# A change to a kernel

A Trainium2 kernel in Tile. Each change is traced through the code before it is run; then its result is given, and at the end why.

## The inputs

From the reference program:

~~~python
D_MODEL = 1024
BATCH = 1
SEQ = 512
DEPTH = 1
N_META = 16
CONV_WIDTH = D_MODEL
CONV_KERNEL = 31
RWKV_HEAD = 64
RWKV_HEADS = D_MODEL // RWKV_HEAD
RWKV_WIDTH = RWKV_HEADS * RWKV_HEAD
DECAY_LORA = 64
ICLR_LORA = 64
GATE_LORA = 160
D_FF = 2816
FFN_KERNEL = 3
ALPHA = (2.0 * DEPTH) ** 0.25
BETA = (8.0 * DEPTH) ** -0.25
LN_EPS = 1e-5
GN_EPS = 64e-5
N_RWKV_COLS = 3 * RWKV_WIDTH + DECAY_LORA + ICLR_LORA + GATE_LORA
N_IN = 2 * CONV_WIDTH + N_RWKV_COLS + 2 * D_MODEL
kernel_name = "hybrid_conformer_rwkv7_gated_deepnorm"
_first_inputs = setup_inputs
_narrow_inputs = setup_inputs
~~~

The reference program's inputs, by name, type and shape:

~~~text
x: float32 [1, 512, 1024]
meta_tokens: float32 [16, 1024]
ln_in_g: float32 [1024]
ln_in_b: float32 [1024]
w_in: float32 [1, 1024, 7456]
b_gate: float32 [1, 2048]
conv_dw: float32 [1, 31, 1024]
conv_dw_b: float32 [1, 1024]
conv_ln_g: float32 [1, 1024]
conv_ln_b: float32 [1, 1024]
w_conv_out: float32 [1, 1024, 1024]
rwkv_mu: float32 [1, 3360]
w0: float32 [1, 1024]
w_decay_up: float32 [1, 64, 1024]
a0: float32 [1, 1024]
a_up: float32 [1, 64, 1024]
g_up: float32 [1, 160, 1024]
k_k: float32 [1, 1024]
k_a: float32 [1, 1024]
r_k: float32 [1, 16, 64]
lnx_g: float32 [1, 1024]
lnx_b: float32 [1, 1024]
w_rwkv_out: float32 [1, 1024, 1024]
w_o: float32 [1, 1024, 1024]
ln1_g: float32 [1, 1024]
ln1_b: float32 [1, 1024]
ffn_up: float32 [1, 1024, 5632]
ffn_dw: float32 [1, 3, 5632]
ffn_down: float32 [1, 2816, 1024]
ln2_g: float32 [1, 1024]
ln2_b: float32 [1, 1024]
~~~

## The kernel

This version passes the check below. Parts that the changes do not touch are left out, as marked.

~~~python
from contextlib import ExitStack
import numpy as np
import concourse.bass as bass
import concourse.tile as tile
from concourse import mybir
from concourse.masks import make_identity
from concourse._compat import with_exitstack
F32 = mybir.dt.float32
F32R = mybir.dt.float32r
AF = mybir.ActivationFunctionType
ALU = mybir.AluOpType
PSUM = bass.MemoryType.PSUM
DRAM = bass.MemoryType.DRAM
P = 128
D = 1024
NK = D // P
SEQ = 512
NMETA = 16
T = SEQ + NMETA
HD = 64
NH = 16
NCH = 9
OFF = 64 - NMETA
DFF = 2816
NF = DFF // P
KC = 31
Q0 = 14
NQ = T - Q0
HALF = ((0, 272), (272, 528))
QH = ((14, 272), (272, 528))
C_RW = 2048
C_R, C_K, C_V = C_RW, C_RW + 1024, C_RW + 2048
C_LORA = C_RW + 3072
C_GA = C_LORA + 288
C_GB = C_GA + 1024
ALPHA = 2.0 ** 0.25
LN_EPS = 1e-5
GN_EPS = 64e-5
EXPM05 = float(np.exp(-0.5))
BACK = 3000
GATES = (2, 2, 2)
UPW = 4
@with_exitstack
def hybrid_block(ctx: ExitStack, tc: tile.TileContext, a, out, dbg=None):
    nc = tc.nc
    V, S, G, TE = nc.vector, nc.scalar, nc.gpsimd, nc.tensor
    def dump(name, ap):
        if dbg is not None and name in dbg:
            nc.sync.dma_start(out=dbg[name], in_=ap)
    def pool(stack, name, side, **kw):
        return stack.enter_context(tc.tile_pool(name=name, bufs=1, side=side, reuse_waits="tile", **kw))
    front = tc.high_priority
    def back():
        return tc.high_priority(offset=-BACK)
    def behind(ins, first, why):
        tc.add_manual_dep(ins.ins, first.ins.name, mybir.DependencyInfo(mybir.DependencyClass.NoSync,
                                                                mybir.DependencyReason.DATA), reason=why)
    cp = pool(ctx, "const", "left")
    dr = ctx.enter_context(tc.tile_pool(name="scratch", bufs=1, space=DRAM))
    ctx_w, ctx_h, ctx_ps = ExitStack(), ExitStack(), ExitStack()
    wp = pool(ctx_w, "weights", "left")
    hp = pool(ctx_h, "hpool", "left")
    psp = pool(ctx_ps, "ps", "left", space=PSUM)
    def bank(tag, bufs):
        return psp.tile([P, 512], F32, name="ps_" + tag, tag=tag, bufs=bufs)
    gbank = lambda: bank("g", 3)
    xbank = lambda: bank("x", 2)
    abank = lambda: bank("a", 2)
    mbank = lambda: bank("m", 1)
    ident = cp.tile([P, P], F32, name="ident")
    make_identity(nc, ident)
    eps_ln = cp.tile([P, 1], F32, name="eps_ln")
    G.memset(eps_ln, LN_EPS)
    eps_gn = cp.tile([P, 1], F32, name="eps_gn")
    G.memset(eps_gn, GN_EPS)
    ones_d = cp.tile([P, P], F32, name="ones_d")
    G.memset(ones_d, 1.0 / D)
    bones = cp.tile([P, P], F32, name="bones")
# ... lines 79 to 81 left out
    e2 = cp.tile([P, 2], F32, name="e2")
# ... lines 83 to 85 left out
    cmask = cp.tile([P, P], F32, name="cmask")
    G.memset(cmask, 1.0)
    for r0 in (0, 64):
        G.affine_select(out=cmask[r0:r0 + 64, 0:64], in_=cmask[r0:r0 + 64, 0:64], pattern=[[1, 64]],
                        compare_op=ALU.is_gt, fill=0.0, base=0, channel_multiplier=-1)
        G.affine_select(out=cmask[r0:r0 + 64, 64:128], in_=cmask[r0:r0 + 64, 64:128], pattern=[[1, 64]],
                        compare_op=ALU.is_ge, fill=0.0, base=0, channel_multiplier=-1)
    smask = cp.tile([P, NCH, 65], F32, name="smask")
    G.memset(smask, 1.0)
    G.memset(smask[:, :, 0:1], 0.0)
    w0_init = cp.tile([64, 16], F32, name="w0_init")
    V.tensor_tensor(out=w0_init, in0=ident[0:64, 0:16], in1=ident[0:64, 16:32], op=ALU.add)
    V.tensor_tensor(out=w0_init, in0=w0_init, in1=ident[0:64, 32:48], op=ALU.add)
    V.tensor_tensor(out=w0_init, in0=w0_init, in1=ident[0:64, 48:64], op=ALU.add)
    prm = cp.tile([P, 128 + 27 + 31 * 8 + 3 * 44], F32, name="prm")
    names = ["ln_in_g", "ln_in_b", "w0", "a0", "k_k", "k_a", "r_k", "lnx_g", "lnx_b", "conv_dw_b",
             "conv_ln_g", "conv_ln_b", "ln1_g", "ln1_b"]
    col = {n: 8 * i for i, n in enumerate(names)}
    C_BG, C_MU, C_CW, C_FW = 112, 128, 155, 155 + 248
    hhi = hp.tile([P, NK, T], F32R, name="hhi")
    hlo = hp.tile([P, NK, T], F32R, name="hlo")
    def pcol(c, j=0, n=1):
        return prm[:, c + j:c + j + n]
    def par(name, j):
        return prm[:, col[name] + j:col[name] + j + 1]
    def split(dst_hi, dst_lo, src, hi_engine="s"):
        if hi_engine == "s":
            S.copy(out=dst_hi, in_=src)
        else:
            V.tensor_copy(out=dst_hi, in_=src)
        V.tensor_tensor(out=dst_lo, in0=src, in1=dst_hi.bitcast(F32), op=ALU.subtract)
    def wload(dram, c0, nk=NK, wpool=None, tag="w", bufs=2):
        wpool = wpool or wp
        with front():
            raw = wpool.tile([P, nk, P], F32, name=tag + "r", tag=tag + "r", bufs=2)
            nc.sync.dma_start(out=raw, in_=dram[:, c0:c0 + P].rearrange("(k p) n -> p k n", p=P))
            hi = wpool.tile([P, nk, P], F32R, name=tag + "h", tag=tag + "h", bufs=bufs)
            lo = wpool.tile([P, nk, P], F32R, name=tag + "l", tag=tag + "l", bufs=bufs)
            split(hi, lo, raw)
        return hi, lo
    def gemm(ps, w, xh, xl, sl, nk=NK):
        wh, wl = w
        for k in range(nk):
            TE.matmul(ps, wh[:, k, :], xh(k, sl), start=(k == 0), stop=False)
            TE.matmul(ps, wl[:, k, :], xh(k, sl), start=False, stop=False)
            TE.matmul(ps, wh[:, k, :], xl(k, sl), start=False, stop=(k == nk - 1))
    hh = lambda k, sl: hhi[:, k, sl]
    hl = lambda k, sl: hlo[:, k, sl]
    w_in = a["w_in"][0]
    with tc.tile_pool(name="start", bufs=1, side="right", reuse_waits="tile") as st:
        xt = []
        for i in range(5):
            n = NMETA if i == 0 else P
            x_t = st.tile([P, D], F32, name=f"x_t{i}")
            src = a["meta_tokens"] if i == 0 else a["x"][0, (i - 1) * P:i * P, :]
            nc.sync.dma_start(out=x_t[:n], in_=src)
            xt.append((x_t, n))
        rows = [st.tile([P, P], F32, name=f"prow{i}") for i in range(6)]
        for n, c in col.items():
            src = a[n].rearrange("(r p) -> r p", p=P) if len(a[n].shape) == 1 else \
                (a[n][0].rearrange("(r q) n -> r (q n)", q=2) if n == "r_k" else
                 a[n][0].rearrange("(r p) -> r p", p=P))
            G.dma_start(out=rows[0][c:c + 8, :], in_=src)
        G.dma_start(out=rows[0][112:128, :], in_=a["b_gate"][0].rearrange("(r p) -> r p", p=P))
        mu = a["rwkv_mu"][0]
        G.memset(rows[1], 0.0)
        G.dma_start(out=rows[1][0:26, :], in_=mu[0:3328].rearrange("(r p) -> r p", p=P))
        G.dma_start(out=rows[1][26:27, 0:32], in_=mu[3328:3360].rearrange("(r p) -> r p", p=32))
        cw = a["conv_dw"][0].rearrange("j (c p) -> (j c) p", p=P)
        G.dma_start(out=rows[2], in_=cw[0:128])
        G.dma_start(out=rows[3][0:120, :], in_=cw[128:248])
        fw = a["ffn_dw"][0].rearrange("j (c p) -> (j c) p", p=P)
        G.dma_start(out=rows[4][0:88, :], in_=fw[0:88])
        G.dma_start(out=rows[5][0:44, :], in_=fw[88:132])
        c0 = 0
        for r, n in zip(rows, (128, 27, 128, 120, 88, 44)):
            pt = mbank()
            TE.transpose(pt[:, 0:n], r[0:n, :], ident[0:n, 0:n])
            V.tensor_copy(out=prm[:, c0:c0 + n], in_=pt[:, 0:n])
            c0 += n
        for x_t, n in xt:
            stt = st.tile([P, 2, 6], F32, name="stt", bufs=2)
            for i in range(2):
                V.bn_stats(out=stt[:n, i, :], in_=x_t[:n, 512 * i:512 * i + 512])
            mv = st.tile([P, 2], F32, name="mv", bufs=2)
            V.bn_aggr(out=mv[:n], in_=stt[:n])
            rs = st.tile([P, 1], F32, name="rs", bufs=2)
            S.activation(out=rs[:n], in_=mv[:n, 1:2], func=AF.Sqrt, bias=eps_ln[:n])
            V.reciprocal(out=rs[:n], in_=rs[:n])
            V.tensor_scalar(out=x_t[:n], in0=x_t[:n], scalar1=mv[:n, 0:1], scalar2=rs[:n],
                            op0=ALU.subtract, op1=ALU.mult)
        for hf, (t0, t1) in enumerate(HALF):
            for c in range(NK):
                pt = gbank()
                cols = 0
                for x_t, n in (xt[0:3] if hf == 0 else xt[3:5]):
                    TE.transpose(pt[:, cols:cols + n], x_t[0:n, c * P:(c + 1) * P], ident[0:n, 0:n])
                    cols += n
                hf_t = st.tile([P, 272], F32, name="hf_t", bufs=3)
                S.activation(out=hf_t[:, :cols], in_=pt[:, :cols], func=AF.Identity,
                             scale=par("ln_in_g", c), bias=par("ln_in_b", c))
                split(hhi[:, c, t0:t1], hlo[:, c, t0:t1], hf_t[:, :cols], "v")
        dump("hhi", hhi.bitcast(F32))
        dump("hlo", hlo.bitcast(F32))
    drv = cp.tile([P, 8 * 7 + 27 + 248 + 16], F32, name="drv")
    D_NKK, D_HKK, D_HKA, D_FKA, D_HW0, D_HA0 = (8 * i for i in range(6))
    D_OMU, D_HCW, D_HBG = 56, 83, 331
    def dcol(c, j=0, n=1):
        return drv[:, c + j:c + j + n]
    def derive(dst, src, n, mul, add=0.0):
        V.tensor_scalar(out=drv[:, dst:dst + n], in0=prm[:, src:src + n], scalar1=mul, scalar2=add,
                        op0=ALU.mult, op1=ALU.add)
    derive(D_OMU, C_MU, 27, -1.0, 1.0)
    derive(D_NKK, col["k_k"], 8, -1.0)
    derive(D_HKK, col["k_k"], 8, 0.5)
    derive(D_HKA, col["k_a"], 8, 0.5)
    derive(D_FKA, col["k_a"], 8, -0.5, 1.0)
    derive(D_HW0, col["w0"], 8, 0.5)
    derive(D_HA0, col["a0"], 8, 0.5)
# ... lines 205 to 208 left out
    ra = pool(ctx_a1, "proj", "right")
    c_dr = dr.tile([NK, P, NQ], F32, name="c_dr")
    o_dr = dr.tile([NK, P, NQ], F32, name="o_dr")
    g_dr = dr.tile([2 * NK, P, NQ], F32, name="g_dr")
    ya_dr = dr.tile([NK, P, NQ], F32, name="ya_dr")
    def shifted_gemm(dst, off, w, mi, rows=P):
        G.memset(dst[:, 0:off + 1], 0.0)
        for t0, t1 in HALF:
# ... lines 217 to 226 left out
    lx = ra.tile([P, T], F32, name="lx")
    lg0 = sp.tile([P, T], F32, name="lg0")
    lg1 = sp.tile([32, T], F32, name="lg1")
    for i, (dst, rows_) in enumerate(((lx, P), (lg0, P), (lg1, 32))):
        shifted_gemm(dst, 0, wload(w_in, C_LORA + P * i), 24 + i, rows_)
    S.activation(out=lx[0:64, :], in_=lx[0:64, :], func=AF.Tanh)
    for t_ in (lg0, lg1):
        S.activation(out=t_, in_=t_, func=AF.Tanh, scale=0.5)
        V.tensor_scalar(out=t_, in0=t_, scalar1=0.5, scalar2=0.5, op0=ALU.mult, op1=ALU.add)
    def rkv(p):
        k = ra.tile([P, OFF + T], F32, name="k", bufs=2)
        v = ra.tile([P, 64 + OFF + T], F32, name="v", bufs=2)
        r = ra.tile([P, OFF + T], F32, name="r", bufs=2)
        for i, (dst, c, off) in enumerate(((k, C_K, OFF), (v, C_V, OFF + 64), (r, C_R, OFF))):
            shifted_gemm(dst, off, wload(w_in, c + P * p), p + (8, 16, 0)[i])
        return r, k, v
    def prep(p, r, k, v):
        wup = ra.tile([P, P], F32, name="wup", bufs=2)
        nc.sync.dma_start(out=wup[0:64, :], in_=a["w_decay_up"][0, :, P * p:P * p + P])
        nc.sync.dma_start(out=wup[64:128, :], in_=a["a_up"][0, :, P * p:P * p + P])
        E = ra.tile([P, NCH, 65], F32, name="E")
        cum = ra.tile([P, NCH, 65], F32, name="cum")
        Ei = ra.tile([P, NCH, 65], F32, name="Ei")
        th = ra.tile([P, OFF + T], F32, name="th")
        G.memset(E, 0.0)
        G.memset(th[:, 0:OFF], 0.0)
        for hf, (t0, t1) in enumerate(HALF):
# ... lines 254 to 268 left out
        V.tensor_scalar(out=E[:, :, 1:65], in0=E[:, :, 1:65], scalar1=-0.5 * EXPM05, scalar2=-0.5 * EXPM05,
                        op0=ALU.mult, op1=ALU.add)
        V.tensor_tensor_scan(out=cum.rearrange("p c t -> p (c t)"), data0=smask.rearrange("p c t -> p (c t)"),
                             data1=E.rearrange("p c t -> p (c t)"), initial=0.0, op0=ALU.mult, op1=ALU.add)
        S.activation(out=E, in_=cum, func=AF.Exp)
        S.activation(out=Ei, in_=cum, func=AF.Exp, scale=-1.0)
        lc = sp.tile([P, NCH], F32, name="lc", bufs=4)
        V.tensor_copy(out=lc, in_=E[:, :, 64])
        AR = sp.tile([P, NCH, P], F32, name="AR", bufs=2)
        BK = ra.tile([P, NCH, P], F32, name="BK", bufs=1)
        c3 = lambda x: x.rearrange("p (c t) -> p c t", t=64)
        r3, k3, th3 = c3(r), c3(k), c3(th)
        V.scalar_tensor_tensor(out=AR[:, :, 0:64], in0=k3, scalar=dcol(D_NKK, p), in1=E[:, :, 0:64],
                               op0=ALU.mult, op1=ALU.mult)
        V.tensor_tensor(out=AR[:, :, 64:128], in0=r3, in1=E[:, :, 1:65], op=ALU.mult)
        V.scalar_tensor_tensor(out=BK[:, :, 0:64], in0=th3, scalar=1.0, in1=k3, op0=ALU.add, op1=ALU.mult)
        V.scalar_tensor_tensor(out=BK[:, :, 0:64], in0=BK[:, :, 0:64], scalar=dcol(D_HKK, p),
                               in1=Ei[:, :, 1:65], op0=ALU.mult, op1=ALU.mult)
        sq = ra.tile([P, OFF + T], F32, name="sq", tag="tmp", bufs=2)
        S.activation(out=sq, in_=k, func=AF.Square, scale=par("k_k", p))
        S.activation(out=th, in_=th, func=AF.Identity, scale=dcol(D_HKA, p), bias=dcol(D_FKA, p))
        V.tensor_tensor(out=BK[:, :, 64:128], in0=k3, in1=th3, op=ALU.mult)
        rk = ra.tile([P, OFF + T], F32, name="rk", tag="tmp", bufs=2)
        V.scalar_tensor_tensor(out=c3(rk), in0=r3, scalar=par("r_k", p), in1=BK[:, :, 64:128],
                               op0=ALU.mult, op1=ALU.mult)
        V.tensor_tensor(out=BK[:, :, 64:128], in0=BK[:, :, 64:128], in1=Ei[:, :, 1:65], op=ALU.mult)
# ... lines 295 to 298 left out
        nsc = ra.tile([P, NCH, 2], F32, name="nsc", bufs=2)
        G.memset(nsc[64:128], 1.0)
        V.tensor_scalar(out=nsc[0:64, 0, :], in0=pm[0:64, 0:2], scalar1=1e-24, scalar2=None, op0=ALU.max)
        V.tensor_scalar(out=nsc[0:64, 1:9:2, :], in0=pm[0:64, 2:10].rearrange("p (c h) -> p c h", h=2),
                        scalar1=1e-24, scalar2=None, op0=ALU.max)
        V.tensor_scalar(out=nsc[0:64, 2:9:2, :], in0=pm[64:128, 2:10].rearrange("p (c h) -> p c h", h=2),
                        scalar1=1e-24, scalar2=None, op0=ALU.max)
        V.reciprocal(out=nsc[0:64], in_=nsc[0:64])
        bv = sp.tile([P, NQ], F32, name="bv", bufs=4)
        for t0, t1 in QH:
# ... lines 309 to 313 left out
        Gt = sp.tile([P, 2, NCH, P], F32, name="Gt", bufs=2)
# ... lines 315 to 324 left out
        BT = sp.tile([P, NCH, P], F32, name="BT", bufs=2)
        UV = sp.tile([P, NCH, P], F32, name="UV", bufs=2)
        for c0, c1 in ((0, 1), (1, 5), (5, 9)):
# ... lines 328 to 340 left out
    a21 = sp.tile([P, 8, P], F32, name="a21")
    t22 = sp.tile([P, 8, P], F32, name="t22")
    G.memset(a21, 0.0)
    G.memset(t22, 0.0)
    def solve(prs):
        dA = dr.tile([32, 64, 64], F32, name="dA", bufs=2)
        dA0 = dr.tile([4, 16, 16], F32, name="dA0", bufs=2)
        dT = dr.tile([2, 32, 32, 32], F32, name="dT", bufs=2)
        dT0 = dr.tile([64, 16], F32, name="dT0", bufs=2)
# ... lines 350 to 354 left out
        L = sp.tile([P, 32, 32], F32, name="L")
        W = sp.tile([P, 16, 32], F32, name="W")
        L0 = sp.tile([64, 16, 16], F32, name="L0")
        W0 = sp.tile([64, 16], F32, name="W0")
        a21s = sp.tile([P, 8, 32], F32, name="a21s", tag="s22")
# ... lines 360 to 375 left out
        S.copy(out=W0, in_=w0_init)
# ... lines 377 to 379 left out
        tmp = sp.tile([P, 160], F32, name="stmp")
# ... lines 381 to 393 left out
        G.dma_start(out=dT0, in_=W0)
# ... lines 395 to 398 left out
        t11 = sp.tile([P, 8, 32], F32, name="t11")
        t22s = sp.tile([P, 8, 32], F32, name="t22s", tag="s22")
# ... lines 401 to 409 left out
        t11n = sp.tile([P, 8, 32], F32, name="t11n")
        V.transpose(out=t11n.rearrange("p u t -> p (u t)"), in_=t11.rearrange("p u t -> p (u t)"))
        for i in range(4):
            S.copy(out=t22[32 * i:32 * i + 32, :, 32 * i:32 * i + 32], in_=t22s[32 * i:32 * i + 32])
        pt = abank()
        for u in range(8):
            TE.matmul(pt[:, 32 * u:32 * u + 32], a21[:, u, :], t11n[:, u, :], start=True, stop=True)
        pp = sp.tile([P, 8, 32], F32, name="pp", tag="t11")
        S.copy(out=pp, in_=pt[:, 0:256].rearrange("p (u t) -> p u t", t=32))
# ... lines 419 to 424 left out
    def chain(prs):
        Y = sp.tile([P, 5, 2 * P], F32, name="Y")
        G.memset(Y[0:64, 0, :], 0.0)
        for pr in prs:
            pr["S"] = sp.tile([P, P], F32, name="S0", bufs=2)
            G.memset(pr["S"], 0.0)
        mm = lambda o, l, r, start: TE.matmul(o, l, r, start=start, stop=True, skip_group_check=True)
        for c in range(NCH):
            for i, pr in enumerate(prs):
                X = xbank()
                Gt, UV, St = pr["G"], pr["UV"], pr["S"]
                if c > 0:
                    TE.matmul(X[:, 0:P], pr["AR"][:, c, :], St, start=True, stop=False, skip_group_check=True)
                for h in range(2):
                    hs = slice(64 * h, 64 * h + 64)
                    mm(X[0:64, hs], Gt[64:128, h, c, 0:64], UV[64:128, c, hs], c == 0 and h == 0)
                R = sp.tile([64, P], F32, name="R", bufs=3)
                S.copy(out=R, in_=X[0:64, 0:P])
                for h in range(2):
                    hs = slice(64 * h, 64 * h + 64)
                    mm(X[0:64, P + 64 * h:P + 64 * h + 64], Gt[0:64, h, c, 0:64], R[:, hs], False)
                S.copy(out=UV[0:64, c, :], in_=X[0:64, P:2 * P])
                for h in range(2):
                    hs = slice(64 * h, 64 * h + 64)
                    mm(X[64:128, hs], Gt[:, h, c, 64:128], UV[:, c, hs], c == 0 and h == 0)
                y0 = 0 if c % 2 == 1 else 64
                if c < NCH - 1:
                    mm(X[:, 2 * P:3 * P], pr["BT"][:, c, :], UV[:, c, :], False)
                    if c > 0:
                        SL = sp.tile([P, P], F32, name="SL", bufs=2)
                        S.activation(out=SL, in_=St, func=AF.Copy, scale=pr["lc"][:, c:c + 1])
                    for h in range(2):
                        hs = slice(64 * h, 64 * h + 64)
                        xs = X[hs, 2 * P + 64 * h:2 * P + 64 * h + 64]
                        if c > 0:
                            V.scalar_tensor_tensor(out=St[hs, hs], in0=xs, scalar=pr["lc"][hs, c:c + 1],
                                                   in1=SL[hs, hs], op0=ALU.mult, op1=ALU.add)
                        else:
                            V.tensor_scalar(out=St[hs, hs], in0=xs, scalar1=pr["lc"][hs, c:c + 1], scalar2=None,
                                            op0=ALU.mult)
                S.copy(out=Y[y0:y0 + 64, (c + 1) // 2, P * i:P * i + P], in_=X[64:128, 0:P])
        return Y
    def finish(prs, Y):
        yv = Y.rearrange("p s (h n) -> p (s h) n", n=HD)
        ng = 5 * 4
        mean = sp.tile([P, ng], F32, name="gmean")
        V.tensor_reduce(out=mean, in_=yv, axis=mybir.AxisListType.X, op=ALU.add)
        V.tensor_scalar(out=mean, in0=mean, scalar1=1.0 / HD, scalar2=None, op0=ALU.mult)
        V.tensor_tensor(out=yv, in0=yv, in1=mean.unsqueeze(2).broadcast_to([P, ng, HD]), op=ALU.subtract)
        ysq = sp.tile([P, ng, HD], F32, name="ysq")
        S.activation(out=ysq, in_=yv, func=AF.Square)
        var = sp.tile([P, ng], F32, name="gvar")
        V.tensor_reduce(out=var, in_=ysq, axis=mybir.AxisListType.X, op=ALU.add)
        S.activation(out=var, in_=var, func=AF.Sqrt, scale=1.0 / HD, bias=eps_gn)
        V.reciprocal(out=var, in_=var)
        V.tensor_tensor(out=yv, in0=yv, in1=var.unsqueeze(2).broadcast_to([P, ng, HD]), op=ALU.mult)
        for i, pr in enumerate(prs):
            p = pr["p"]
            pt = abank()
            for s in range(1, 5):
                TE.transpose(pt[:, P * (s - 1):P * s], Y[:, s, P * i:P * i + P], ident)
            pm = mbank()
            TE.transpose(pm[:, 0:32], Y[96:128, 0, P * i:P * i + P], ident[96:128, 96:128])
            gup = sp.tile([P, 2, P], F32, name="gup", bufs=2)
            nc.sync.dma_start(out=gup[:, 0, :], in_=a["g_up"][0, 0:128, P * p:P * p + P])
            nc.sync.dma_start(out=gup[0:32, 1, :], in_=a["g_up"][0, 128:160, P * p:P * p + P])
            on = sp.tile([P, NQ], F32, name="on")
            S.activation(out=on[:, 0:2], in_=pm[:, 30:32], func=AF.Identity, scale=par("lnx_g", p),
                         bias=par("lnx_b", p))
            S.activation(out=on[:, 2:NQ], in_=pt, func=AF.Identity, scale=par("lnx_g", p), bias=par("lnx_b", p))
            V.tensor_tensor(out=on, in0=on, in1=pr["bv"], op=ALU.add)
            for t0, t1 in QH:
                pg = mbank()
                n = t1 - t0
                TE.matmul(pg[:, :n], gup[:, 0, :], lg0[:, t0:t1], start=True, stop=False)
                TE.matmul(pg[:, :n], gup[0:32, 1, :], lg1[:, t0:t1], start=False, stop=True)
                V.tensor_tensor(out=on[:, t0 - Q0:t1 - Q0], in0=pg[:, :n], in1=on[:, t0 - Q0:t1 - Q0], op=ALU.mult)
            nc.sync.dma_start(out=o_dr[p], in_=on)
    def glu_conv(j, after):
        w2 = wload(w_in, 1024 + P * j)
        w1 = wload(w_in, P * j)
        cpad = ra.tile([P, KC - 1 + T], F32, name="cpad", bufs=2)
        G.memset(cpad[:, 0:KC - 1], 0.0)
        sg = ra.tile([P, T], F32, name="sg", tag="tmp", bufs=2)
        for t0, t1 in HALF:
            n = t1 - t0
            pt = gbank()
            gemm(pt[:, :n], w2, hh, hl, slice(t0, t1))
            with front():
                S.activation(out=sg[:, t0:t1], in_=pt[:, :n], func=AF.Tanh, scale=0.5)
        for t0, t1 in HALF:
            n = t1 - t0
            pt = gbank()
            gemm(pt[:, :n], w1, hh, hl, slice(t0, t1))
            with front():
                V.scalar_tensor_tensor(out=cpad[:, KC - 1 + t0:KC - 1 + t1], in0=sg[:, t0:t1], scalar=1.0,
                                       in1=pt[:, :n], op0=ALU.add, op1=ALU.mult)
        with back():
            acc = ra.tile([P, NQ], F32, name="cacc", bufs=2)
            S.activation(out=acc, in_=cpad[:, Q0:Q0 + NQ], func=AF.Identity, scale=dcol(D_HCW, j),
                         bias=par("conv_dw_b", j))
            for i in range(1, KC):
                ins = V.scalar_tensor_tensor(out=acc, in0=cpad[:, Q0 + i:Q0 + i + NQ], scalar=dcol(D_HCW, 8 * i + j),
                                       in1=acc, op0=ALU.mult, op1=ALU.add)
                if i == 1:
                    behind(ins, after, "convolution behind the substitution")
            nc.sync.dma_start(out=c_dr[j], in_=acc)
    def gate(j):
        w = wload(w_in, C_GA + P * j)
        gt = sp.tile([P, NQ], F32, name="gt", bufs=2)
        for t0, t1 in QH:
            pt = gbank()
            n = t1 - t0
            gemm(pt[:, :n], w, hh, hl, slice(t0, t1))
            with front():
                S.activation(out=gt[:, t0 - Q0:t1 - Q0], in_=pt[:, :n], func=AF.Tanh, scale=0.5,
                             bias=dcol(D_HBG, j))
        nc.sync.dma_start(out=g_dr[j], in_=gt)
    qsl = [(slice(t0 - Q0, t1 - Q0), t1 - t0) for t0, t1 in QH]
    raw = {p: rkv(p) for p in (0, 1)}
    gates = list(range(16))
    for g in range(4):
        prs = [prep(p, *raw.pop(p)) for p in (2 * g, 2 * g + 1)]
        last = solve(prs)
        Y = chain(prs)
        finish(prs, Y)
        for j in (2 * g, 2 * g + 1):
# ... lines 552 to 562 left out
    zt = lambda dt, name: rb.tile([P, NQ], dt, name=name, tag="z", bufs=17)
    cs = []
    csum = rb.tile([P, NQ], F32, name="csum")
# ... lines 566 to 573 left out
    qsum = rb.tile([P, NQ], F32, name="qsum")
    rstd = rb.tile([P, NQ], F32, name="rstd")
# ... lines 576 to 582 left out
        S.activation(out=sq, in_=cs[j], func=AF.Square)
# ... lines 584 to 588 left out
        S.activation(out=rstd[:, sl], in_=pm[:, :n], func=AF.Sqrt, bias=eps_ln)
        V.reciprocal(out=rstd[:, sl], in_=rstd[:, sl])
    zh, zl = [], []
    for j in range(NK):
        V.tensor_tensor(out=cs[j], in0=cs[j], in1=rstd, op=ALU.mult)
        S.activation(out=cs[j], in_=cs[j], func=AF.Silu, scale=par("conv_ln_g", j), bias=par("conv_ln_b", j))
# ... lines 595 to 597 left out
    for j in range(NK):
        ga = rb.tile([P, NQ], F32, name="ga", bufs=2)
# ... lines 600 to 607 left out
        nc.sync.dma_start(out=ya_dr[j], in_=ga)
    ctx_b1.close()
    ctx_a2.close()
    ctx_b2, ctx_o, ctx_r = ExitStack(), ExitStack(), ExitStack()
    op = pool(ctx_o, "rout", "right")
    mp = pool(ctx_b2, "mix", "left")
    ot = lambda dt, name: op.tile([P, NQ], dt, name=name, tag="ot", bufs=16)
    yt = lambda dt, name: mp.tile([P, NQ], dt, name=name, tag="yt", bufs=16)
    oh, ol, yh, yl = [], [], [], []
    for j in range(NK):
        o_t = op.tile([P, NQ], F32, name="o_t", bufs=2)
# ... lines 619 to 622 left out
    for j in range(NK):
        gb_ = op.tile([P, NQ], F32, name="gb_", bufs=2)
        nc.sync.dma_start(out=gb_, in_=g_dr[8 + j])
        ya = op.tile([P, NQ], F32, name="ya", bufs=2)
# ... lines 627 to 630 left out
        for sl, n in qsl:
# ... lines 632 to 638 left out
            V.scalar_tensor_tensor(out=yl[j][:, sl], in0=ya[:, sl], scalar=0.5, in1=yh[j][:, sl].bitcast(F32),
                                   op0=ALU.mult, op1=ALU.subtract)
    ctx_o.close()
    rp = pool(ctx_r, "resid", "right")
    h1h = rp.tile([P, NK, NQ], F32R, name="h1h")
    h1l = rp.tile([P, NK, NQ], F32R, name="h1l")
    ctx_f = ExitStack()
    fw = pool(ctx_f, "upw", "right")
    for (t0, t1), (sl, n) in zip(QH, qsl):
        pm, pv = abank(), abank()
        xs = []
        for j in range(NK):
# ... lines 651 to 653 left out
            x1 = mp.tile([P, 258], F32, name="x1", tag="x1", bufs=10)[:, :n]
# ... lines 655 to 661 left out
        with front():
            for j in range(NK):
                V.tensor_tensor(out=xs[j], in0=xs[j], in1=pm[:, :n], op=ALU.subtract)
                sq = mp.tile([P, 258], F32, name="xsq", bufs=2)[:, :n]
                S.activation(out=sq, in_=xs[j], func=AF.Square)
                TE.matmul(pv[:, :n], ones_d, sq, start=(j == 0), stop=(j == NK - 1))
            rs1 = mp.tile([P, 258], F32, name="rs1")[:, :n]
# ... lines 669 to 674 left out
    dump("h1", h1h.bitcast(F32))
    fl = ExitStack()
    ctx_b2.close()
    ctx_h.close()
    ctx_w.close()
    fp = pool(fl, "ffn", "left")
    hidh = fp.tile([P, NF, SEQ], F32R, name="hidh")
    hidl = fp.tile([P, NF, SEQ], F32R, name="hidl")
    res = fp.tile([P, 4, D], F32, name="res")
    ctx_u = ExitStack()
    up = pool(ctx_u, "up", "left")
    def up_block(js):
        us = {}
        ws = [(j, i) for j in js for i in range(2)]
        wt = {x: wload(a["ffn_up"][0], DFF * x[1] + P * x[0], wpool=fw, tag="u", bufs=UPW) for x in ws}
        pu = {x: up.tile([P, NQ], F32, name="pu", bufs=UPW) for x in ws}
        for sl, n in qsl:
            for x in ws:
                pt = gbank()
                gemm(pt[:, :n], wt[x], lambda k, s: h1h[:, k, s], lambda k, s: h1l[:, k, s], sl)
                with front():
                    S.copy(out=pu[x][:, sl], in_=pt[:, :n])
        for j, i in ws:
            m = NF * i + j
            u = up.tile([P, SEQ], F32, name="u", bufs=3)
            p_ = pu[(j, i)]
            V.tensor_scalar(out=u, in0=p_[:, 0:SEQ], scalar1=pcol(C_FW, m), scalar2=None, op0=ALU.mult)
            for t in (1, 2):
                V.scalar_tensor_tensor(out=u, in0=p_[:, t:t + SEQ], scalar=pcol(C_FW, 44 * t + m), in1=u,
                                       op0=ALU.mult, op1=ALU.add)
            us[i] = u
            if i == 1:
                S.activation(out=us[1], in_=us[1], func=AF.Silu)
                V.tensor_tensor(out=us[0], in0=us[0], in1=us[1], op=ALU.mult)
                split(hidh[:, j, :], hidl[:, j, :], us[0])
    up_block([0, 1])
    for j in range(2, NF):
        up_block([j])
        if j < 2 + NK:
            c = j - 2
            h1 = up.tile([P, SEQ], F32, name="u", tag="u", bufs=3)
# ... lines 716 to 719 left out
            V.tensor_copy(out=res[:, :, P * c:P * c + P], in_=pt.rearrange("p (t x) -> p t x", x=P))
    ctx_u.close()
    ctx_f.close()
    ctx_r.close()
    ctx_ps.close()
    dn = pool(fl, "down", "right")
    psf = pool(fl, "psf", "left", space=PSUM)
    g2 = dn.tile([P, D], F32, name="g2")
    b2 = dn.tile([P, D], F32, name="b2")
    nc.sync.dma_start(out=g2, in_=a["ln2_g"][0].partition_broadcast(P))
    nc.sync.dma_start(out=b2, in_=a["ln2_b"][0].partition_broadcast(P))
    acc = [[psf.tile([P, 512], F32, name="psf", tag="f", bufs=8) for _ in range(2)] for _ in range(4)]
    wd = []
    for k in range(NF):
        with front():
            raw_w = dn.tile([P, D], F32, name="dwr", bufs=3)
            nc.sync.dma_start(out=raw_w, in_=a["ffn_down"][0, P * k:P * k + P, :])
            wh = dn.tile([P, D], F32R, name="dwh", bufs=4)
            wl = dn.tile([P, D], F32R, name="dwl", bufs=4)
            split(wh, wl, raw_w)
        wd.append((wh, wl))
    def down(k, t):
        ts = slice(P * t, P * t + P)
        for d in range(2):
            ds = slice(512 * d, 512 * d + 512)
            TE.matmul(acc[t][d], hidh[:, k, ts], wd[k][0][:, ds], start=(k == 0), stop=False)
            TE.matmul(acc[t][d], hidl[:, k, ts], wd[k][0][:, ds], start=False, stop=False)
            TE.matmul(acc[t][d], hidh[:, k, ts], wd[k][1][:, ds], start=False, stop=(k == NF - 1))
    for k in range(NF - 4):
        for t in range(4):
            down(k, t)
    for t in range(4):
        for k in range(NF - 4, NF):
            down(k, t)
        x2 = dn.tile([P, D], F32, name="x2", bufs=2)
        st2 = dn.tile([P, 2, 6], F32, name="st2", bufs=2)
        for d in range(2):
            ds = slice(512 * d, 512 * d + 512)
            V.scalar_tensor_tensor(out=x2[:, ds], in0=res[:, t, ds], scalar=ALPHA, in1=acc[t][d],
                                   op0=ALU.mult, op1=ALU.add)
            V.bn_stats(out=st2[:, d, :], in_=x2[:, ds])
        mv2 = dn.tile([P, 2], F32, name="mv2", bufs=2)
        V.bn_aggr(out=mv2, in_=st2)
        rs2 = dn.tile([P, 1], F32, name="rs2", bufs=2)
        S.activation(out=rs2, in_=mv2[:, 1:2], func=AF.Sqrt, bias=eps_ln)
        V.reciprocal(out=rs2, in_=rs2)
        V.tensor_scalar(out=x2, in0=x2, scalar1=mv2[:, 0:1], scalar2=rs2, op0=ALU.subtract, op1=ALU.mult)
        V.tensor_tensor(out=x2, in0=x2, in1=g2, op=ALU.mult)
        V.tensor_tensor(out=x2, in0=x2, in1=b2, op=ALU.add)
        nc.sync.dma_start(out=out[0, P * t:P * t + P, :], in_=x2)
    fl.close()
_INS = ["x", "meta_tokens", "ln_in_g", "ln_in_b", "w_in", "b_gate", "conv_dw", "conv_dw_b", "conv_ln_g",
        "conv_ln_b", "w_conv_out", "rwkv_mu", "w0", "w_decay_up", "a0", "a_up", "g_up", "k_k", "k_a", "r_k",
        "lnx_g", "lnx_b", "w_rwkv_out", "w_o", "ln1_g", "ln1_b", "ffn_up", "ffn_dw", "ffn_down", "ln2_g", "ln2_b"]
def kernel(**inputs):
    import concourse.bacc as bacc
# ... lines 776 to 778 left out
    for name in _INS:
        v = np.ascontiguousarray(inputs[name])
        arrays[f"in_{name}_dram"] = v
        aps[name] = nc.dram_tensor(f"in_{name}_dram", v.shape, mybir.dt.from_np(v.dtype), kind="ExternalInput").ap()
    out = nc.dram_tensor("out_0_dram", (1, SEQ, D), F32, kind="ExternalOutput").ap()
# ... lines 784 to 788 left out
~~~

## The check

Each version is built for the chip and then run in the instruction-level simulator with its race detector on. The run must end, and the outputs must be finite and agree with the reference within bounds. A version can fail by a data race, a semaphore race, a deadlock, NaN or inf, wrong values, a read of memory that it has not written, or a refusal by the build. The simulator fills memory that was never written with NaN and refuses most reads of bytes that still belong to an earlier tile. Tile gives a tile its slot at its first write; tiles of one tag take their slots in the order in which the code first writes them, while other ready work may be reordered; a deadlock over slots is found when the kernel is built.

## Change 1, to the kernel above

~~~diff
--- before.py
+++ after.py
@@ -38,8 +38,8 @@
 GN_EPS = 64e-5
 EXPM05 = float(np.exp(-0.5))
 BACK = 3000
-GATES = (2, 2, 2)
-UPW = 4
+GATES = (1, 1, 2)
+GLU = ((0, 1, 2), (3, 4, 5), (6, 7), ())
 @with_exitstack
 def hybrid_block(ctx: ExitStack, tc: tile.TileContext, a, out, dbg=None):
     nc = tc.nc
@@ -98,10 +98,10 @@
     V.tensor_tensor(out=w0_init, in0=w0_init, in1=ident[0:64, 32:48], op=ALU.add)
     V.tensor_tensor(out=w0_init, in0=w0_init, in1=ident[0:64, 48:64], op=ALU.add)
     prm = cp.tile([P, 128 + 27 + 31 * 8 + 3 * 44], F32, name="prm")
-    names = ["ln_in_g", "ln_in_b", "w0", "a0", "k_k", "k_a", "r_k", "lnx_g", "lnx_b", "conv_dw_b",
+    names = ["w0", "a0", "k_k", "k_a", "r_k", "lnx_g", "lnx_b", "conv_dw_b",
              "conv_ln_g", "conv_ln_b", "ln1_g", "ln1_b"]
-    col = {n: 8 * i for i, n in enumerate(names)}
-    C_BG, C_MU, C_CW, C_FW = 112, 128, 155, 155 + 248
+    col = {n: 43 + 8 * i for i, n in enumerate(names)}
+    C_MU, C_BG, C_CW, C_FW = 16, 139, 155, 155 + 248
     hhi = hp.tile([P, NK, T], F32R, name="hhi")
     hlo = hp.tile([P, NK, T], F32R, name="hlo")
     def pcol(c, j=0, n=1):
@@ -114,15 +114,17 @@
         else:
             V.tensor_copy(out=dst_hi, in_=src)
         V.tensor_tensor(out=dst_lo, in0=src, in1=dst_hi.bitcast(F32), op=ALU.subtract)
-    def wload(dram, c0, nk=NK, wpool=None, tag="w", bufs=2):
+    def wsplit(raw_ap, shape, wpool):
         wpool = wpool or wp
         with front():
-            raw = wpool.tile([P, nk, P], F32, name=tag + "r", tag=tag + "r", bufs=2)
-            nc.sync.dma_start(out=raw, in_=dram[:, c0:c0 + P].rearrange("(k p) n -> p k n", p=P))
-            hi = wpool.tile([P, nk, P], F32R, name=tag + "h", tag=tag + "h", bufs=bufs)
-            lo = wpool.tile([P, nk, P], F32R, name=tag + "l", tag=tag + "l", bufs=bufs)
+            raw = wp.tile(shape, F32, name="wr", tag="wr", bufs=2)
+            nc.sync.dma_start(out=raw, in_=raw_ap)
+            hi = wpool.tile(shape, F32R, name="wh", tag="wh", bufs=2)
+            lo = wpool.tile(shape, F32R, name="wl", tag="wl", bufs=2)
             split(hi, lo, raw)
         return hi, lo
+    def wload(dram, c0, wpool=None):
+        return wsplit(dram[:, c0:c0 + P].rearrange("(k p) n -> p k n", p=P), [P, NK, P], wpool)
     def gemm(ps, w, xh, xl, sl, nk=NK):
         wh, wl = w
         for k in range(nk):
@@ -132,61 +134,6 @@
     hh = lambda k, sl: hhi[:, k, sl]
     hl = lambda k, sl: hlo[:, k, sl]
     w_in = a["w_in"][0]
-    with tc.tile_pool(name="start", bufs=1, side="right", reuse_waits="tile") as st:
-        xt = []
-        for i in range(5):
-            n = NMETA if i == 0 else P
-            x_t = st.tile([P, D], F32, name=f"x_t{i}")
-            src = a["meta_tokens"] if i == 0 else a["x"][0, (i - 1) * P:i * P, :]
-            nc.sync.dma_start(out=x_t[:n], in_=src)
-            xt.append((x_t, n))
-        rows = [st.tile([P, P], F32, name=f"prow{i}") for i in range(6)]
-        for n, c in col.items():
-            src = a[n].rearrange("(r p) -> r p", p=P) if len(a[n].shape) == 1 else \
-                (a[n][0].rearrange("(r q) n -> r (q n)", q=2) if n == "r_k" else
-                 a[n][0].rearrange("(r p) -> r p", p=P))
-            G.dma_start(out=rows[0][c:c + 8, :], in_=src)
-        G.dma_start(out=rows[0][112:128, :], in_=a["b_gate"][0].rearrange("(r p) -> r p", p=P))
-        mu = a["rwkv_mu"][0]
-        G.memset(rows[1], 0.0)
-        G.dma_start(out=rows[1][0:26, :], in_=mu[0:3328].rearrange("(r p) -> r p", p=P))
-        G.dma_start(out=rows[1][26:27, 0:32], in_=mu[3328:3360].rearrange("(r p) -> r p", p=32))
-        cw = a["conv_dw"][0].rearrange("j (c p) -> (j c) p", p=P)
-        G.dma_start(out=rows[2], in_=cw[0:128])
-        G.dma_start(out=rows[3][0:120, :], in_=cw[128:248])
-        fw = a["ffn_dw"][0].rearrange("j (c p) -> (j c) p", p=P)
-        G.dma_start(out=rows[4][0:88, :], in_=fw[0:88])
-        G.dma_start(out=rows[5][0:44, :], in_=fw[88:132])
-        c0 = 0
-        for r, n in zip(rows, (128, 27, 128, 120, 88, 44)):
-            pt = mbank()
-            TE.transpose(pt[:, 0:n], r[0:n, :], ident[0:n, 0:n])
-            V.tensor_copy(out=prm[:, c0:c0 + n], in_=pt[:, 0:n])
-            c0 += n
-        for x_t, n in xt:
-            stt = st.tile([P, 2, 6], F32, name="stt", bufs=2)
-            for i in range(2):
-                V.bn_stats(out=stt[:n, i, :], in_=x_t[:n, 512 * i:512 * i + 512])
-            mv = st.tile([P, 2], F32, name="mv", bufs=2)
-            V.bn_aggr(out=mv[:n], in_=stt[:n])
-            rs = st.tile([P, 1], F32, name="rs", bufs=2)
-            S.activation(out=rs[:n], in_=mv[:n, 1:2], func=AF.Sqrt, bias=eps_ln[:n])
-            V.reciprocal(out=rs[:n], in_=rs[:n])
-            V.tensor_scalar(out=x_t[:n], in0=x_t[:n], scalar1=mv[:n, 0:1], scalar2=rs[:n],
-                            op0=ALU.subtract, op1=ALU.mult)
-        for hf, (t0, t1) in enumerate(HALF):
-            for c in range(NK):
-                pt = gbank()
-                cols = 0
-                for x_t, n in (xt[0:3] if hf == 0 else xt[3:5]):
-                    TE.transpose(pt[:, cols:cols + n], x_t[0:n, c * P:(c + 1) * P], ident[0:n, 0:n])
-                    cols += n
-                hf_t = st.tile([P, 272], F32, name="hf_t", bufs=3)
-                S.activation(out=hf_t[:, :cols], in_=pt[:, :cols], func=AF.Identity,
-                             scale=par("ln_in_g", c), bias=par("ln_in_b", c))
-                split(hhi[:, c, t0:t1], hlo[:, c, t0:t1], hf_t[:, :cols], "v")
-        dump("hhi", hhi.bitcast(F32))
-        dump("hlo", hlo.bitcast(F32))
     drv = cp.tile([P, 8 * 7 + 27 + 248 + 16], F32, name="drv")
     D_NKK, D_HKK, D_HKA, D_FKA, D_HW0, D_HA0 = (8 * i for i in range(6))
     D_OMU, D_HCW, D_HBG = 56, 83, 331
@@ -195,8 +142,64 @@
     def derive(dst, src, n, mul, add=0.0):
         V.tensor_scalar(out=drv[:, dst:dst + n], in0=prm[:, src:src + n], scalar1=mul, scalar2=add,
                         op0=ALU.mult, op1=ALU.add)
-    derive(D_OMU, C_MU, 27, -1.0, 1.0)
-    derive(D_NKK, col["k_k"], 8, -1.0)
+    with tc.tile_pool(name="start", bufs=1, side="right", reuse_waits="tile") as st:
+        prow = [st.tile([P, P], F32, name=f"prow{i}") for i in range(6)]
+        with front():
+            xt = []
+            for i in range(5):
+                n = NMETA if i == 0 else P
+                x_t = st.tile([P, D], F32, name=f"x_t{i}")
+                src = a["meta_tokens"] if i == 0 else a["x"][0, (i - 1) * P:i * P, :]
+                nc.sync.dma_start(out=x_t[:n], in_=src)
+                xt.append((x_t, n))
+            vec = lambda n: (a[n] if len(a[n].shape) == 1 else a[n][0]).rearrange("(r p) -> r p", p=P)
+            mu = a["rwkv_mu"][0]
+            nc.scalar.dma_start(out=prow[0][0:8, :], in_=vec("ln_in_g"))
+            nc.scalar.dma_start(out=prow[0][8:16, :], in_=vec("ln_in_b"))
+            nc.scalar.dma_start(out=prow[0][16:42, :], in_=mu[0:3328].rearrange("(r p) -> r p", p=P))
+            nc.scalar.dma_start(out=prow[0][42:43, 0:32], in_=mu[3328:3360].rearrange("(r p) -> r p", p=32))
+            nc.scalar.dma_start(out=prow[0][42:43, 32:128], in_=mu[3232:3328].rearrange("(r p) -> r p", p=96))
+        for i, n in enumerate(names):
+            src = a[n][0].rearrange("(r q) n -> r (q n)", q=2) if n == "r_k" else vec(n)
+            G.dma_start(out=prow[1][8 * i:8 * i + 8, :], in_=src)
+        G.dma_start(out=prow[1][96:112, :], in_=vec("b_gate"))
+        cw = a["conv_dw"][0].rearrange("j (c p) -> (j c) p", p=P)
+        G.dma_start(out=prow[2], in_=cw[0:128])
+        G.dma_start(out=prow[3][0:120, :], in_=cw[128:248])
+        fw = a["ffn_dw"][0].rearrange("j (c p) -> (j c) p", p=P)
+        G.dma_start(out=prow[4][0:88, :], in_=fw[0:88])
+        G.dma_start(out=prow[5][0:44, :], in_=fw[88:132])
+        def load_params(i, c0, n):
+            pt = mbank()
+            TE.transpose(pt[:, 0:n], prow[i][0:n, :], ident[0:n, 0:n])
+            V.tensor_copy(out=prm[:, c0:c0 + n], in_=pt[:, 0:n])
+        with front():
+            load_params(0, 0, 43)
+            for hf, (t0, t1) in enumerate(HALF):
+                xs = xt[0:3] if hf == 0 else xt[3:5]
+                for x_t, n in xs:
+                    stt = st.tile([P, 2, 6], F32, name="stt", bufs=2)
+                    for i in range(2):
+                        V.bn_stats(out=stt[:n, i, :], in_=x_t[:n, 512 * i:512 * i + 512])
+                    mv = st.tile([P, 2], F32, name="mv", bufs=2)
+                    V.bn_aggr(out=mv[:n], in_=stt[:n])
+                    rs = st.tile([P, 1], F32, name="rs", bufs=2)
+                    S.activation(out=rs[:n], in_=mv[:n, 1:2], func=AF.Sqrt, bias=eps_ln[:n])
+                    V.reciprocal(out=rs[:n], in_=rs[:n])
+                    V.tensor_scalar(out=x_t[:n], in0=x_t[:n], scalar1=mv[:n, 0:1], scalar2=rs[:n],
+                                    op0=ALU.subtract, op1=ALU.mult)
+                for c in range(NK):
+                    pt = gbank()
+                    cols = 0
+                    for x_t, n in xs:
+                        TE.transpose(pt[:, cols:cols + n], x_t[0:n, c * P:(c + 1) * P], ident[0:n, 0:n])
+                        cols += n
+                    hf_t = st.tile([P, 272], F32, name="hf_t", bufs=3)
+                    S.activation(out=hf_t[:, :cols], in_=pt[:, :cols], func=AF.Identity,
+                                 scale=prm[:, c:c + 1], bias=prm[:, 8 + c:9 + c])
+                    split(hhi[:, c, t0:t1], hlo[:, c, t0:t1], hf_t[:, :cols], "v")
+                if hf == 0:
+                    derive(D_NKK, col["k_k"], 8, -1.0)
     derive(D_HKK, col["k_k"], 8, 0.5)
     derive(D_HKA, col["k_a"], 8, 0.5)
     derive(D_FKA, col["k_a"], 8, -0.5, 1.0)
@@ -503,24 +506,23 @@
     def glu_conv(j, after):
         w2 = wload(w_in, 1024 + P * j)
         w1 = wload(w_in, P * j)
-        cpad = ra.tile([P, KC - 1 + T], F32, name="cpad", bufs=2)
+        cpad = ra.tile([P, KC - 1 + T], F32, name="cpad", bufs=3)
         G.memset(cpad[:, 0:KC - 1], 0.0)
-        sg = ra.tile([P, T], F32, name="sg", tag="tmp", bufs=2)
         for t0, t1 in HALF:
             n = t1 - t0
             pt = gbank()
             gemm(pt[:, :n], w2, hh, hl, slice(t0, t1))
             with front():
-                S.activation(out=sg[:, t0:t1], in_=pt[:, :n], func=AF.Tanh, scale=0.5)
+                S.activation(out=cpad[:, KC - 1 + t0:KC - 1 + t1], in_=pt[:, :n], func=AF.Tanh, scale=0.5)
         for t0, t1 in HALF:
             n = t1 - t0
             pt = gbank()
             gemm(pt[:, :n], w1, hh, hl, slice(t0, t1))
             with front():
-                V.scalar_tensor_tensor(out=cpad[:, KC - 1 + t0:KC - 1 + t1], in0=sg[:, t0:t1], scalar=1.0,
-                                       in1=pt[:, :n], op0=ALU.add, op1=ALU.mult)
+                c_ = cpad[:, KC - 1 + t0:KC - 1 + t1]
+                V.scalar_tensor_tensor(out=c_, in0=c_, scalar=1.0, in1=pt[:, :n], op0=ALU.add, op1=ALU.mult)
         with back():
-            acc = ra.tile([P, NQ], F32, name="cacc", bufs=2)
+            acc = ra.tile([P, NQ], F32, name="cacc", bufs=1)
             S.activation(out=acc, in_=cpad[:, Q0:Q0 + NQ], func=AF.Identity, scale=dcol(D_HCW, j),
                          bias=par("conv_dw_b", j))
             for i in range(1, KC):
@@ -548,7 +550,7 @@
         last = solve(prs)
         Y = chain(prs)
         finish(prs, Y)
-        for j in (2 * g, 2 * g + 1):
+        for j in GLU[g]:
             glu_conv(j, last)
         if g < 3:
             for p in (2 * g + 2, 2 * g + 3):
@@ -608,9 +610,9 @@
         nc.sync.dma_start(out=ya_dr[j], in_=ga)
     ctx_b1.close()
     ctx_a2.close()
-    ctx_b2, ctx_o, ctx_r = ExitStack(), ExitStack(), ExitStack()
-    op = pool(ctx_o, "rout", "right")
-    mp = pool(ctx_b2, "mix", "left")
+    ctx_b2, ctx_o = ExitStack(), ExitStack()
+    op = pool(ctx_o, "rout", "left")
+    mp = pool(ctx_b2, "mix", "right")
     ot = lambda dt, name: op.tile([P, NQ], dt, name=name, tag="ot", bufs=16)
     yt = lambda dt, name: mp.tile([P, NQ], dt, name=name, tag="yt", bufs=16)
     oh, ol, yh, yl = [], [], [], []
@@ -639,11 +641,9 @@
             V.scalar_tensor_tensor(out=yl[j][:, sl], in0=ya[:, sl], scalar=0.5, in1=yh[j][:, sl].bitcast(F32),
                                    op0=ALU.mult, op1=ALU.subtract)
     ctx_o.close()
-    rp = pool(ctx_r, "resid", "right")
-    h1h = rp.tile([P, NK, NQ], F32R, name="h1h")
-    h1l = rp.tile([P, NK, NQ], F32R, name="h1l")
+    h1h, h1l = hhi[:, :, Q0:T], hlo[:, :, Q0:T]
     ctx_f = ExitStack()
-    fw = pool(ctx_f, "upw", "right")
+    fw = pool(ctx_f, "upw", "left")
     for (t0, t1), (sl, n) in zip(QH, qsl):
         pm, pv = abank(), abank()
         xs = []
@@ -675,19 +675,17 @@
     dump("h1", h1h.bitcast(F32))
     fl = ExitStack()
     ctx_b2.close()
-    ctx_h.close()
-    ctx_w.close()
-    fp = pool(fl, "ffn", "left")
+    fp = pool(fl, "ffn", "right")
     hidh = fp.tile([P, NF, SEQ], F32R, name="hidh")
     hidl = fp.tile([P, NF, SEQ], F32R, name="hidl")
     res = fp.tile([P, 4, D], F32, name="res")
     ctx_u = ExitStack()
-    up = pool(ctx_u, "up", "left")
+    up = pool(ctx_u, "up", "right")
     def up_block(js):
         us = {}
         ws = [(j, i) for j in js for i in range(2)]
-        wt = {x: wload(a["ffn_up"][0], DFF * x[1] + P * x[0], wpool=fw, tag="u", bufs=UPW) for x in ws}
-        pu = {x: up.tile([P, NQ], F32, name="pu", bufs=UPW) for x in ws}
+        wt = {x: wload(a["ffn_up"][0], DFF * x[1] + P * x[0], fw if x[1] else wp) for x in ws}
+        pu = {x: up.tile([P, NQ], F32, name="pu", bufs=4) for x in ws}
         for sl, n in qsl:
             for x in ws:
                 pt = gbank()
@@ -719,41 +717,31 @@
                 TE.transpose(pt[:, P * t:P * t + P], h1[:, P * t:P * t + P], ident)
             V.tensor_copy(out=res[:, :, P * c:P * c + P], in_=pt.rearrange("p (t x) -> p t x", x=P))
     ctx_u.close()
-    ctx_f.close()
-    ctx_r.close()
     ctx_ps.close()
     dn = pool(fl, "down", "right")
     psf = pool(fl, "psf", "left", space=PSUM)
     g2 = dn.tile([P, D], F32, name="g2")
     b2 = dn.tile([P, D], F32, name="b2")
-    nc.sync.dma_start(out=g2, in_=a["ln2_g"][0].partition_broadcast(P))
-    nc.sync.dma_start(out=b2, in_=a["ln2_b"][0].partition_broadcast(P))
+    nc.scalar.dma_start(out=g2, in_=a["ln2_g"][0].partition_broadcast(P))
+    nc.scalar.dma_start(out=b2, in_=a["ln2_b"][0].partition_broadcast(P))
     acc = [[psf.tile([P, 512], F32, name="psf", tag="f", bufs=8) for _ in range(2)] for _ in range(4)]
-    wd = []
-    for k in range(NF):
-        with front():
-            raw_w = dn.tile([P, D], F32, name="dwr", bufs=3)
-            nc.sync.dma_start(out=raw_w, in_=a["ffn_down"][0, P * k:P * k + P, :])
-            wh = dn.tile([P, D], F32R, name="dwh", bufs=4)
-            wl = dn.tile([P, D], F32R, name="dwl", bufs=4)
-            split(wh, wl, raw_w)
-        wd.append((wh, wl))
-    def down(k, t):
+    wd = [wsplit(a["ffn_down"][0, P * k:P * k + P, :], [P, D], fw if k % 2 else wp) for k in range(NF)]
+    def down(k, t, d):
         ts = slice(P * t, P * t + P)
-        for d in range(2):
-            ds = slice(512 * d, 512 * d + 512)
-            TE.matmul(acc[t][d], hidh[:, k, ts], wd[k][0][:, ds], start=(k == 0), stop=False)
-            TE.matmul(acc[t][d], hidl[:, k, ts], wd[k][0][:, ds], start=False, stop=False)
-            TE.matmul(acc[t][d], hidh[:, k, ts], wd[k][1][:, ds], start=False, stop=(k == NF - 1))
+        ds = slice(512 * d, 512 * d + 512)
+        TE.matmul(acc[t][d], hidh[:, k, ts], wd[k][0][:, ds], start=(k == 0), stop=False)
+        TE.matmul(acc[t][d], hidl[:, k, ts], wd[k][0][:, ds], start=False, stop=False)
+        TE.matmul(acc[t][d], hidh[:, k, ts], wd[k][1][:, ds], start=False, stop=(k == NF - 1))
     for k in range(NF - 4):
         for t in range(4):
-            down(k, t)
+            for d in range(2):
+                down(k, t, d)
     for t in range(4):
-        for k in range(NF - 4, NF):
-            down(k, t)
         x2 = dn.tile([P, D], F32, name="x2", bufs=2)
         st2 = dn.tile([P, 2, 6], F32, name="st2", bufs=2)
         for d in range(2):
+            for k in range(NF - 4, NF):
+                down(k, t, d)
             ds = slice(512 * d, 512 * d + 512)
             V.scalar_tensor_tensor(out=x2[:, ds], in0=res[:, t, ds], scalar=ALPHA, in1=acc[t][d],
                                    op0=ALU.mult, op1=ALU.add)
@@ -763,11 +751,17 @@
         rs2 = dn.tile([P, 1], F32, name="rs2", bufs=2)
         S.activation(out=rs2, in_=mv2[:, 1:2], func=AF.Sqrt, bias=eps_ln)
         V.reciprocal(out=rs2, in_=rs2)
-        V.tensor_scalar(out=x2, in0=x2, scalar1=mv2[:, 0:1], scalar2=rs2, op0=ALU.subtract, op1=ALU.mult)
-        V.tensor_tensor(out=x2, in0=x2, in1=g2, op=ALU.mult)
-        V.tensor_tensor(out=x2, in0=x2, in1=b2, op=ALU.add)
-        nc.sync.dma_start(out=out[0, P * t:P * t + P, :], in_=x2)
+        for d in range(2):
+            ds = slice(512 * d, 512 * d + 512)
+            V.scalar_tensor_tensor(out=x2[:, ds], in0=x2[:, ds], scalar=mv2[:, 0:1], in1=g2[:, ds],
+                                   op0=ALU.subtract, op1=ALU.mult)
+            V.scalar_tensor_tensor(out=x2[:, ds], in0=x2[:, ds], scalar=rs2, in1=b2[:, ds],
+                                   op0=ALU.mult, op1=ALU.add)
+            nc.sync.dma_start(out=out[0, P * t:P * t + P, ds], in_=x2[:, ds])
     fl.close()
+    ctx_f.close()
+    ctx_h.close()
+    ctx_w.close()
 _INS = ["x", "meta_tokens", "ln_in_g", "ln_in_b", "w_in", "b_gate", "conv_dw", "conv_dw_b", "conv_ln_g",
         "conv_ln_b", "w_conv_out", "rwkv_mu", "w0", "w_decay_up", "a0", "a_up", "g_up", "k_k", "k_a", "r_k",
         "lnx_g", "lnx_b", "w_rwkv_out", "w_o", "ln1_g", "ln1_b", "ffn_up", "ffn_dw", "ffn_down", "ln2_g", "ln2_b"]
~~~

### Trace

1. The hunks, in order.
 - Constants: `GATES` becomes (1, 1, 2), `UPW` goes, `GLU` is new.
 - `names` loses two entries. `col` starts at 43, `C_MU` = 16, `C_BG` = 139; `C_CW` and `C_FW` stay.
 - `wload` becomes a wrapper of `wsplit`. Its tags are `wr` in `wp`, and `wh`/`wl` in `wp` or a given pool, two slots each.
 - The `start` block is removed and put back after `derive`. It has `prow` tiles, some scalar-queue DMAs, `load_params`, and `derive(D_NKK...)` inside the loop. The old `derive(D_OMU...)` and `derive(D_NKK...)` lines go.
 - `glu_conv`: `cpad` has 3 slots, `cacc` 1, and `sg` is replaced by `cpad` itself.
 - The convolution blocks follow `GLU[g]`.
 - `rout` moves left and `mix` right. `h1h`/`h1l` become views of `hhi`/`hlo`, and `upw` moves left.
 - `ffn` and `up` move right. The up weights alternate between `fw` and `wp`.
 - The down weights come from `wsplit`. `down` takes `d`, and the final norm uses two fused operations per half.
 - The closes of `ctx_f`, `ctx_h` and `ctx_w` move to the end.

2. Layout of `prm`. Twelve names from 43 give `w0` 43, `a0` 51, `k_k` 59, `k_a` 67, `r_k` 75, `lnx_g` 83, `lnx_b` 91, `conv_dw_b` 99, `conv_ln_g` 107, `conv_ln_b` 115, `ln1_g` 123, `ln1_b` 131, ending at 139. `b_gate` takes 139 to 155, where `C_CW` starts. `C_MU` = 16 with 27 columns ends at 43. The numbering has neither overlap nor hole, and its width is still 535 columns.

3. Who writes `prm`? The old block looped over `zip(rows, (128, 27, 128, 120, 88, 44))` and made six transposes and six copies, filling columns 0 to 535. That loop is removed. The new writer is `V.tensor_copy(out=prm[:, c0:c0 + n], in_=pt[:, 0:n])` inside `load_params(i, c0, n)`. Its printed calls number one: `load_params(0, 0, 43)`. That covers columns 0 to 42, which hold `ln_in_g`, `ln_in_b` and `mu`. `prow[1]` to `prow[5]` are filled by DMA, and nothing reads them.

4. Could the other calls sit in omitted lines? The diff hunk header says 8 old lines become 64. The hunk prints 6 context lines and 58 added lines, which is 64, so the hunk is complete. The omitted lines 205 to 208 belong to the passing version, which has no `load_params`, and no hunk edits them. No further call exists there.

5. First read of the unwritten part. At `hf == 0`, `derive(D_NKK, col["k_k"], 8, -1.0)` expands to `V.tensor_scalar(... in0=prm[:, 59:67] ...)`. Its only possible writer would be a transpose of `prow[1]`, and that is never made. The next derives read 59:67, 67:75, 43:51 and 51:59, all above 42. `glu_conv` reads `par("conv_dw_b", j)` at 99 upward, and the up blocks read `pcol(C_FW, m)` at 403 upward. No order of the schedule supplies these bytes: the read is on every path.

6. `D_OMU`, separately. `derive(D_OMU, C_MU, 27, -1.0, 1.0)` was the printed writer of `drv[:, 56:83]`, and it is removed without a replacement. Its source columns 16 to 42 are at least present. The readers would be in `shifted_gemm`, which is partly left out, so this second gap is noted without resting on it.

7. The rest of the start block. `prow[0]` rows 0 to 41 are written in full. Row 42 gets columns 0:32 and 32:128, the latter from `mu[3232:3328]`, which is 96 values. The transpose reads rows 0:43 only, all of them written. Tile 0 of `xt` has 16 rows, and each use is cut to `:n`. Bias `prm[:, 8 + c:9 + c]` lies in 8 to 15. This part is sound.

8. Weight slots. Is there a slot cycle? `up_block([0, 1])` needs four pairs: (0,0) and (1,0) in `wp`, (0,1) and (1,1) in `fw`, two each. In the down phase k = 18 to 21 stay live over all t: 18 and 20 in `wp`, 19 and 21 in `fw`. Two slots each again suffice. k = 20 takes the pair that 16 leaves, and the loop to k = 17 finishes before the tail. The `[P, NK, P]` and `[P, D]` shapes both take 4096 bytes per partition. No cycle appears.

9. `glu_conv`. Tanh writes `cpad[:, 30 + t0:30 + t1]`, then the vector operation reads and overwrites exactly those bytes, elementwise and at the same addresses. Its second input is PSUM, one only, which VectorE permits. The single `cacc` slot is released by its store to `c_dr[j]`, which waits on nothing later. `GLU` covers 0 to 7 once each. Pool growth is 2240 - 2080 = 160 bytes for those two tags, each rounded up to 32; the full total cannot be formed.

10. Space in the last phases, per partition. Weights take 24576, `hpool` 33792, `upw` 16384, the hidden tiles 90112, `res` 16384. `up` is 8320 + 6144 = 14464, and constants are about 8000. The sum is about 203700. In the down phase `dn` has about 16500 instead, giving about 205800. The Trainium skill's SBUF page puts the usable size at about 208 KiB, or 212992 bytes, so there are about 7 KiB spare.

11. Pool nesting. On the left, `rout` closes before `upw` opens. On the right, `mix` closes before `ffn`, and `up` before `down`. The end closes right-hand pools, then `upw`, `hpool`, `weights`. The order is last-in first-out on each side. `ctx_ps` closes before the eight `psf` banks are taken, which fills PSUM exactly.

12. `h1h = hhi[:, :, Q0:T]` has 514 columns, the old width. The earlier gate and convolution readers of `hhi` access the same tile object, so the dependency tracking sees the overwrite. The lines that fill `h1h` are partly left out.

13. Final norm: (x - mean) * g, then * rs + b, equals the former result. Each half is stored after its own second operation, so the algebra and ranges agree.

14. Weighing. Steps 8 to 13 give no fault. Step 5 gives a certain one: columns 43 to 534 of `prm` have no writer, and `derive(D_NKK...)` reads 59:67 early in the program. The missing `D_OMU` write is a later fault of the same kind. NaN in the outputs would only be a consequence of reading those bytes, so the forecast is a read of memory that was never written.

Verdict before the run: it reads memory that it has not written, or goes out of bounds (chance of passing: 2 in 100).

### Result

The version read memory that it had not written, or went out of bounds.

~~~text
RuntimeError: Attempt to read data for sbuf tensor prm_101 (id: 15) accessed memory that's uninitialized
~~~

## Trying a fix

Steps 3 and 5 found this: `prm_101` is `prm`, of which only columns 0 to 42 are written, while `derive(D_NKK...)` reads 59:67. The patch makes the five missing `load_params` calls and also restores `derive(D_OMU...)`, the second gap of step 6.

~~~diff
--- before.py
+++ after.py
@@ -200,5 +200,9 @@
                     split(hhi[:, c, t0:t1], hlo[:, c, t0:t1], hf_t[:, :cols], "v")
                 if hf == 0:
+                    load_params(1, 43, 112)
+                    derive(D_OMU, C_MU, 27, -1.0, 1.0)
                     derive(D_NKK, col["k_k"], 8, -1.0)
+        for i, c0, n in ((2, 155, 128), (3, 283, 120), (4, 403, 88), (5, 491, 44)):
+            load_params(i, c0, n)
     derive(D_HKK, col["k_k"], 8, 0.5)
     derive(D_HKA, col["k_a"], 8, 0.5)
~~~

The calls cover 43:155, 155:283, 283:403, 403:491 and 491:535, each as wide as its filled `prow` rows and each before its readers. `mbank` has one slot, but every transpose is followed by its own copy, so no cycle arises. No tile is added. The remaining risk is a later fault that the early NaN read hid, such as a wrong value in partly omitted code; it looks small. Chance of passing: 88 in 100.

The patched version passed the check.

By the ranges above, all of `prm` now has a writer, and the pass confirms that no read comes before its write; it was not run on a chip. The patch cures the fault and gives up no part of the change. "No tile is added" is false: each call takes one by `pt = mbank()`, in the existing slot.

## Why change 1 failed

The rule that decides is the check's: a version can fail by a read of memory that it has not written, here the read of `prm` by `V.tensor_scalar`. Before the change the loop over `zip(rows, (128, 27, 128, 120, 88, 44))` protected these lines, since it filled all 535 columns ahead of every `derive`. The same rule covers `drv[:, 56:83]`, which the removed `derive(D_OMU, C_MU, 27, -1.0, 1.0)` had filled.

A chip would be harmed too: by the code, the decay, key, bias and convolution parameters would be whatever bytes SBUF held. Not run on a chip.

The trace in hindsight. The forecast was right, and by the real cause. Step 3 decided it by listing the single call of `load_params`; step 4 ruled out a hidden call by counting 6 context and 58 added lines against the header's 64, and step 5 found the first read of unwritten columns in code order, 59:67.

Step 6 named a second gap, the lost write of `drv[:, 56:83]`. The failing run did not reach a report on it, and the patched version has it repaired, so no run tested it alone. Its readers are not printed; the step placed them in `shifted_gemm`, which is partly left out. The pass of the patched version, which keeps the weight slots, pools, space and final norm of steps 8 to 13, agrees with their closing them in the simulator.

To carry over. When a loop that fills a packed parameter tile is turned into a helper, add up the column ranges of the helper's calls against the columns that are read, and check that each derived block of columns still has its writer before its first read.
